# A change to a kernel

A Trainium2 kernel in Tile. Each change is traced through the code before it is run; then its result is given, and at the end why.

## The inputs

From the reference program:

~~~python
D_MODEL = 1024
BATCH = 1
SEQ = 2048
DEPTH = 1
CHUNK = 64
D_MIX = D_MODEL
D_ATT = D_MIX // 2
N_ATT_HEADS = 8
ATT_HEAD_DIM = D_ATT // N_ATT_HEADS
LEFT_CHUNKS = 8
BAND = (LEFT_CHUNKS + 1) * CHUNK
REL_CLIP = 128
D_GLA_V = D_MIX - D_ATT
N_GLA_HEADS = 4
D_GLA_K = D_GLA_V // 2
GLA_HEAD_K = D_GLA_K // N_GLA_HEADS
GLA_HEAD_V = D_GLA_V // N_GLA_HEADS
GLA_LOW_RANK = 16
GLA_TAU = 16.0
D_PLE = 256
LN_EPS = 1e-5
RMS_EPS = 1e-6
DEEPNORM_ALPHA = (2.0 * DEPTH) ** 0.25
DEEPNORM_BETA = (8.0 * DEPTH) ** -0.25
D_IN_PROJ = 4 * D_ATT + 2 * D_GLA_K + 2 * D_GLA_V + GLA_LOW_RANK
kernel_name = "hymba_chunked_attn_gla_deepnorm"
_first_inputs = setup_inputs
_narrow_inputs = setup_inputs
~~~

The reference program's inputs, by name, type and shape:

~~~text
x: float32 [1, 2048, 1024]
p: float32 [1, 1, 2048, 256]
ln_in_g: float32 [1024]
ln_in_b: float32 [1024]
w_in: float32 [1, 1024, 3600]
w_gla_gate: float32 [1, 16, 256]
b_gla_gate: float32 [1, 256]
rel_bias: float32 [1, 8, 257]
gla_norm_g: float32 [1, 4, 128]
w_out: float32 [1, 1024, 1024]
w_ple: float32 [1, 256, 1024]
w_ple_gate: float32 [1, 1024, 1024]
b_ple_gate: float32 [1, 1024]
ln_g: float32 [1, 1024]
ln_b: float32 [1, 1024]
~~~

## The kernel

This version passes the check below. Parts that the changes do not touch are left out, as marked.

~~~python
import heapq
from contextlib import ExitStack
import numpy as np
import concourse.bacc as bacc
import concourse.bass as bass
import concourse.tile as tile
from concourse import mybir
from concourse._compat import with_exitstack
from concourse.bass_utils import run_bass_kernel_spmd
import concourse._compat as _compat
def _quiet(msg, *args, **kwargs):
    kwargs.pop("level", None)
_compat.warn_once_per_call_stack = _quiet
_compat.log.warn_once_per_call_stack = _quiet
try:
    bass.log.warn_once_per_call_stack = _quiet
except Exception:
    pass
F32 = mybir.dt.float32
F32R = mybir.dt.float32r
I32 = mybir.dt.int32
AF = mybir.ActivationFunctionType
OP = mybir.AluOpType
AX = mybir.AxisListType
NEG = -1e30
ALPHA = 2.0 ** 0.25
NU = 61
DELAY = 1
NL = 2
LN_EPS = 1e-5
RMS_EPS = 1e-6
TAU_INV = 1.0 / 16.0
QSCALE = 0.125
@with_exitstack
def hymba_layer_kernel(
    ctx: ExitStack,
    tc: tile.TileContext,
    x: bass.AP,
    p: bass.AP,
    wi: bass.AP,
    wv: bass.AP,
    wo: bass.AP,
    wpg: bass.AP,
    wple: bass.AP,
    vec: bass.AP,
    lnrow: bass.AP,
    relr: bass.AP,
    wgate: bass.AP,
    out: bass.AP,
):
    nc = tc.nc
    seq = x.shape[0]
    NSB = seq // 1024
    base = ctx.enter_context(tc.tile_pool(name="base", bufs=1))
    pool_w = ctx.enter_context(tc.tile_pool(name="pool_w", bufs=8))
    pool_r = ctx.enter_context(tc.tile_pool(name="pool_r", bufs=2))
    pool_u = ctx.enter_context(tc.tile_pool(name="pool_u", bufs=NU))
    pool_p = ctx.enter_context(tc.tile_pool(name="pool_p", bufs=5))
    pool_t = ctx.enter_context(tc.tile_pool(name="pool_t", bufs=4))
    small = ctx.enter_context(tc.tile_pool(name="small", bufs=4))
    dram = ctx.enter_context(tc.tile_pool(name="dram", bufs=1, space=bass.MemoryType.DRAM))
    pproj = ctx.enter_context(tc.tile_pool(name="pproj", bufs=2, space=bass.MemoryType.PSUM))
    ptp = ctx.enter_context(tc.tile_pool(name="ptp", bufs=1, space=bass.MemoryType.PSUM))
    def U(name, dt=F32):
        return pool_u.tile([128, 512], dt, name=name, tag="u")
# ... lines 66 to 69 left out
    def defer(n, fn, heap=pend):
        clock["n"] += 1
        heapq.heappush(heap, (clock["t"] + n, clock["n"], fn))
    def run_pend(limit, heap=pend):
        while heap and heap[0][0] <= limit:
            heapq.heappop(heap)[2]()
    def step(sd):
        try:
            w = next(sd["gen"])
            sd["due"] += (1 if w is None else w) * sd["scale"]
            sd["done"] += 1
            if sd["done"] == sd["limit"]:
                sd["over"] = True
        except StopIteration:
            sd["over"] = True
    def tick():
        clock["t"] += 1
        run_pend(clock["t"])
        run_pend(clock["t"], lazy)
        for sd in list(sides):
            while not sd["over"] and sd["due"] <= clock["t"]:
                step(sd)
    def set_side(gen, scale=1.0, delay=0.0, limit=None, carry=False):
        sides.append({"gen": gen, "scale": scale, "due": clock["t"] + 1 + delay, "done": 0,
                      "limit": limit, "over": False, "carry": carry})
    def end_sides(every=False):
        for sd in list(sides):
            while not sd["over"] and (every or not sd["carry"]):
                step(sd)
        sides[:] = [sd for sd in sides if not sd["over"]]
    def end_pend():
        run_pend(1 << 60)
# ... lines 102 to 104 left out
    ident = base.tile([128, 128], F32, name="ident")
    anti = base.tile([128, 128], F32, name="anti")
    jp = U("jp", I32)[:, 0:128]
    nc.gpsimd.iota(jp, pattern=[[1, 128]], base=0, channel_multiplier=-1)
    nc.gpsimd.tensor_scalar(ident, jp, 0.0, None, op0=OP.is_equal)
    nc.vector.tensor_scalar(anti, jp, 0.0, None, op0=OP.is_lt)
    nc.vector.memset(anti[64:128, 0:64], 0.0)
    vecs = base.tile([128, 30], F32, name="vecs")
    nc.sync.dma_start(vecs, vec)
    lng, lnb = vecs[:, 0:8], vecs[:, 8:16]
    gnorm, bgate = vecs[:, 24:28], vecs[:, 28:30]
    hbpg = base.tile([128, 8], F32, name="hbpg")
    nc.vector.tensor_scalar(hbpg, vecs[:, 16:24], 0.5, None, op0=OP.mult)
    nhalf = base.tile([128, 8], F32, name="nhalf")
    nc.vector.memset(nhalf, -0.5)
    state = [[base.tile([128, 128], F32, name=f"st{s}_{i}") for i in range(2)] for s in range(2)]
    for s in range(2):
        nc.vector.memset(state[s][0], 0.0)
    wgt = base.tile([128, 256], F32R, name="wgt")
    def copy_split(src, hi, lo, lo_eng):
        nc.vector.tensor_copy(hi, src)
        lo_eng.tensor_tensor(lo, src, hi.bitcast(F32), op=OP.subtract)
    def rstd_of(var, eps, n):
        v1 = small.tile([128, 4], F32, name="v1")
        nc.vector.tensor_scalar(v1[:, :n], var, eps, None, op0=OP.add)
        r = small.tile([128, 4], F32, name="rstd")
        nc.gpsimd.tensor_tensor(r[:, :n], v1[:, :n], nhalf[:, :n], op=OP.pow)
        return r
    def x_load(sb, g, blocks=range(4)):
        xs = []
        for b in blocks:
            t0 = sb * 1024 + g * 512 + b * 128
            xs.append([U("x"), U("x")])
            for hf in range(2):
                nc.sync.dma_start(xs[-1][hf], x[t0:t0 + 128, hf * 512:(hf + 1) * 512])
        return xs
    def pair_stat(sts):
        mv = small.tile([128, 2, 2], F32, name="bmv2")
        for b, st in enumerate(sts):
            nc.vector.bn_aggr(mv[:, b, :], st)
        return mv, rstd_of(mv[:, :, 1], LN_EPS, 2)
    def pair_nm(mv, r):
        nm = small.tile([128, 2], F32, name="nmr2")
        nc.vector.scalar_tensor_tensor(nm, mv[:, :, 0], -1.0, r[:, 0:2], op0=OP.mult, op1=OP.mult)
        return nm
    def x_stat(xs, blocks):
        sts = []
        for b in blocks:
            st = small.tile([128, 2, 6], F32, name="bst")
            for i, h in enumerate(xs[b]):
                nc.vector.bn_stats(st[:, i, :], h)
            sts.append(st)
            yield
        mr = pair_stat(sts)
        yield
        nm = pair_nm(*mr)
        yield mr[1], nm
    def x_half(t, r, nm, b, eng):
        if eng is nc.scalar:
            nc.scalar.activation(t, t, AF.Identity, bias=nm[:, b:b + 1], scale=r[:, b:b + 1])
        else:
            eng.tensor_scalar(t, t, r[:, b:b + 1], nm[:, b:b + 1], op0=OP.mult, op1=OP.add)
    def x_norm(xs, on_act=False):
        for b in range(4):
            st = small.tile([128, 2, 6], F32, name="bst")
            for i, h in enumerate(xs[b]):
                nc.vector.bn_stats(st[:, i, :], h)
            mv = small.tile([128, 2], F32, name="bmv")
            nc.vector.bn_aggr(mv, st)
            r = rstd_of(mv[:, 1:2], LN_EPS, 1)
            yield
            if on_act:
                nm = small.tile([128, 1], F32, name="nmr")
                nc.vector.scalar_tensor_tensor(nm, mv[:, 0:1], -1.0, r[:, 0:1], op0=OP.mult, op1=OP.mult)
            for t in xs[b]:
                if on_act:
                    nc.scalar.activation(t, t, AF.Identity, bias=nm, scale=r[:, 0:1])
                else:
                    nc.vector.tensor_scalar(t, t, mv[:, 0:1], r[:, 0:1], op0=OP.subtract, op1=OP.mult)
            yield
    def ln_T(g, xs, pst, blocks=range(4)):
        c0 = blocks[0] * 128
        c = slice(c0, c0 + 128 * len(blocks))
        for k in range(8):
            ps = pst()
            for b in blocks:
                nc.tensor.transpose(ps[:, b * 128:(b + 1) * 128],
                                    xs[b][k // 4][:, (k % 4) * 128:(k % 4 + 1) * 128], ident)
            t = U("t")
            nc.scalar.activation(t[:, c], ps[:, c], AF.Identity, bias=lnb[:, k:k + 1], scale=lng[:, k:k + 1])
            if c0 == 0:
                hT_hi[k][g] = U("hh", F32R)
                hT_lo[k][g] = U("hl", F32R)
            copy_split(t[:, c], hT_hi[k][g][:, c], hT_lo[k][g][:, c],
                       nc.vector if k % 2 or len(blocks) < 4 else nc.gpsimd)
            yield
    order = []
    wt = {}
    def w_tile(pool, dt, i, name, tag="w"):
        n = order[i].shape[1] * order[i].shape[2]
        return pool.tile([128, 1088], dt, name=name, tag=tag)[:, 0:n].rearrange(
            "p (k c) -> p k c", c=order[i].shape[2])
    def w_load(i, pool=pool_r, tag="r"):
        if i >= len(order) or i in wt:
            return
        wt[i] = w_tile(pool, F32, i, "wraw", tag)
        nc.sync.dma_start(wt[i], order[i])
    def w_split(i, part=None):
        if i not in wt or isinstance(wt[i], tuple) and len(wt[i]) == 2:
            return
        if part != "lo":
            raw = wt[i]
            hi = w_tile(pool_w, F32R, i, "whi")
            if part == "act":
                nc.scalar.activation(hi, raw, AF.Copy)
            else:
                nc.vector.tensor_copy(hi, raw)
            wt[i] = (raw, hi, None)
        if part in (None, "lo"):
            raw, hi, _ = wt[i]
            lo = w_tile(pool_w, F32R, i, "wlo")
            nc.gpsimd.tensor_tensor(lo, raw, hi.bitcast(F32), op=OP.subtract)
            wt[i] = (hi, lo)
    def w_next(i):
        w_split(i)
        w_load(i + 2)
    def w_done(i):
        del wt[i]
        defer(DELAY, lambda: w_next(i + 4), lazy)
    def gemm(i, ks, c0, rhs, evac, last, cols=slice(0, 512), ps=None, lo_last=False):
        w_split(i)
        hi, lo = wt[i]
        if ps is None:
            ps = pproj.tile([128, 512], F32, name="proj")
        n = 3 * ks
        j = 0
        job = [[(k, hi, 0), (k, hi, 1), (k, lo, 0)] for k in range(ks)]
        if lo_last:
            job = [j[:2] for j in job] + [j[2:] for j in job]
# ... lines 244 to 251 left out
        if evac:
            defer(1, lambda: evac(ps))
    def h_rhs(g):
        return lambda k: (hT_hi[k][g], hT_lo[k][g])
    AQ, AK, AV, AG, GQ, GK, GV, GG = 0, 4, 8, 12, 16, 18, 20, 24
    for sb in range(NSB):
# ... lines 258 to 267 left out
    def take(n):
        c = cur[0]
        cur[0] += n
        return list(range(c, c + n))
    def load_rows():
        rows = []
        for i in range(2):
            for hf in range(2):
                t = pool_p.tile([128, 640], F32, name="rows", tag="p")
                nc.sync.dma_start(t[:, 0:512], bass.AP(
                    tensor=lnrow.tensor, offset=lnrow.offset + i * 1024 + hf * 512,
                    ap=[[0, 128], [1, 512]]))
                rows.append(t[:, 0:512])
        return rows
    def ln_store(sb, g, b, hf, y, rows, eng, mul=None):
        (mul or nc.vector).tensor_tensor(y, y, rows[hf], op=OP.mult)
        eng.tensor_tensor(y, y, rows[2 + hf], op=OP.add)
        ln_put(sb, g, b, hf, y)
    def ln_put(sb, g, b, hf, y):
        t0 = sb * 1024 + g * 512 + b * 128
        nc.sync.dma_start(out[t0:t0 + 128, hf * 512:(hf + 1) * 512], y)
    def ln_out(sb, g, rows, ys, pst):
        for b in range(4):
            st = small.tile([128, 2, 6], F32, name="bst")
            pss = []
            for hf in range(2):
                ps = pst()
                for k in range(4):
                    nc.tensor.transpose(ps[:, k * 128:(k + 1) * 128],
                                        ys[hf * 4 + k][:, b * 128:(b + 1) * 128], ident)
                nc.vector.bn_stats(st[:, hf, :], ps)
                pss.append(ps)
                yield
            mv = small.tile([128, 2], F32, name="bmv")
            nc.vector.bn_aggr(mv, st)
            nm = small.tile([128, 1], F32, name="nmu")
            nc.vector.tensor_scalar(nm, mv[:, 0:1], -1.0, None, op0=OP.mult)
            y = [U("ysb"), U("ysb")]
            for hf in range(2):
                nc.scalar.activation(y[hf], pss[hf], AF.Identity, bias=nm)
            r = rstd_of(mv[:, 1:2], LN_EPS, 1)
            yield
            yield
            for hf in range(2):
                nc.vector.scalar_tensor_tensor(y[hf], y[hf], r[:, 0:1], rows[hf],
                                               op0=OP.mult, op1=OP.mult)
                nc.gpsimd.tensor_tensor(y[hf], y[hf], rows[2 + hf], op=OP.add)
                ln_put(sb, g, b, hf, y[hf])
            yield
    def ln_last(sb, g, rows, ys, pst):
        st = [small.tile([128, 8, 6], F32, name="bst8") for _ in range(4)]
        y = [[U("ysb"), U("ysb")] for _ in range(4)]
        pss = {}
        def part(b, ks, ps):
            c = lambda k: slice(k % 4 * 128, k % 4 * 128 + 128)
            for k in ks:
                nc.tensor.transpose(ps[:, c(k)], ys[k][:, b * 128:(b + 1) * 128], ident)
            for k in ks:
                nc.vector.bn_stats(st[b][:, k, :], ps[:, c(k)])
        sc = {}
        def scale(b0):
            mv, r = pair_stat(st[b0:b0 + 2])
            nm = pair_nm(mv, r)
            for b in range(2):
                sc[b0 + b] = mv[:, b, 0:1], r[:, b:b + 1], nm[:, b:b + 1]
        def norm(b, hf):
            src = pss[b] if hf else y[b][0]
            nc.scalar.activation(y[b][hf], src, AF.Identity, bias=sc[b][2], scale=sc[b][1])
        def fin(b, hf, eng, mul=None):
            norm(b, hf)
            ln_store(sb, g, b, hf, y[b][hf], rows, eng, mul)
        def fin_v(b, hf):
            src = pss[b] if hf else y[b][0]
            t = y[b][hf]
            nc.vector.scalar_tensor_tensor(t, src, sc[b][0], rows[hf], op0=OP.subtract, op1=OP.mult)
            nc.vector.scalar_tensor_tensor(t, t, sc[b][1], rows[2 + hf], op0=OP.mult, op1=OP.add)
            ln_put(sb, g, b, hf, t)
        for b in range(4):
            ps = pst(0)
            part(b, range(4), ps)
            nc.scalar.activation(y[b][0], ps, AF.Copy)
            yield 3
        yield 2
        for b in range(2):
            pss[b] = pst(0)
            part(b, range(4, 6), pss[b])
            yield 1
        yield 9
        for b in range(2):
            part(b, range(6, 8), pss[b])
            yield 1.5
        scale(0)
        yield 3
        fin(0, 1, nc.gpsimd)
        fin(0, 0, nc.gpsimd)
        yield 1
        for b in range(2, 4):
            pss[b] = pst(b - 2)
            part(b, range(4, 6), pss[b])
        fin(1, 0, nc.gpsimd, nc.gpsimd)
        yield 3.5
        fin(1, 1, nc.gpsimd)
        yield 2
        yield 100
        for b in range(2, 4):
            part(b, [6], pss[b])
        for b in range(2, 4):
            part(b, [7], pss[b])
        scale(2)
        fin_v(2, 1)
        fin_v(3, 1)
        norm(3, 0)
        norm(2, 0)
        ln_store(sb, g, 2, 0, y[2][0], rows, nc.vector)
        ln_store(sb, g, 3, 0, y[3][0], rows, nc.gpsimd, nc.gpsimd)
    def silu_evac(ps, k, g, first):
        t = U("t")
        nc.scalar.activation(t, ps, AF.Tanh, scale=0.5)
        if first:
            mix[k][g] = U("mix")
            nc.vector.scalar_tensor_tensor(mix[k][g], t, 1.0, ps, op0=OP.add, op1=OP.mult)
        else:
            nc.vector.scalar_tensor_tensor(t, t, 1.0, ps, op0=OP.add, op1=OP.mult)
            nc.vector.scalar_tensor_tensor(mix[k][g], t, 0.5, mix[k][g], op0=OP.mult, op1=OP.mult)
    Fd = dram.tile([8, 128, 768], F32, name="relrows")
    khist = dram.tile([4, 2, 128, 512], F32, name="khist")
    vhist = dram.tile([2, 4, 2, 2, 128, 512], F32, name="vhist")
    def rel_load():
        ext = pool_t.tile([128, 6, 256], F32, name="ext", tag="t").rearrange("p a b -> p (a b)")[0:8, 0:768]
        nc.sync.dma_start(ext[:, 511:767], relr[:, 0:256])
        return ext
    def rel_rows(ext):
        nc.vector.memset(ext[:, 767:768], 0.0)
        nc.vector.tensor_copy(ext[:, 0:511], ext[:, 511:512].to_broadcast([8, 511]))
        nc.scalar.dma_start(Fd, ext[:, None, :].to_broadcast([8, 128, 768]))
    def gla_phase(sb):
        es = ExitStack()
        gps = es.enter_context(tc.tile_pool(name="glaps", bufs=1, space=bass.MemoryType.PSUM))
        glrT = [U("glrT", F32R), U("glrT", F32R)]
        for t in glrT:
            nc.gpsimd.memset(t.bitcast(F32), 0.0)
        antib = anti.bitcast(I32)[:, None, :].to_broadcast([128, 2, 128])
        att = []
        ps_tp = lambda: ptp.tile([128, 512], F32, name="tp")
        ps_kv = lambda: gps.tile([128, 512], F32, name="kvp")
        ins = {}
        def ev_q(u):
            def ev(ps):
                ins[u, "q"] = U("gq")
                nc.scalar.activation(ins[u, "q"], ps, AF.Copy, scale=QSCALE)
            return ev
        def ev_k(u):
            def ev(ps):
                ins[u, "k"] = U("gk")
                nc.scalar.activation(ins[u, "k"], ps, AF.Copy)
            return ev
        def gemm_v(i, u, b0, lo_last=False, last=False):
            g = u % 2
            w_split(i)
            w_split(i + 1)
            nw = max(256, order[i].shape[2])
            W = [wt[i + n] if nw > 256 else [t.rearrange("p (k a) c -> p k (a c)", a=2) for t in wt[i + n]]
# ... lines 430 to 435 left out
            for b in (b0, b0 + 1):
                if nw > 256 or b == b0:
                    ps = pproj.tile([128, 512], F32, name="proj")
                c0 = 0 if nw > 256 else b % 2 * 256
                job = [[(k, hT_hi, 0), (k, hT_lo, 0), (k, hT_hi, 1)] for k in range(8)]
                if lo_last:
# ... lines 442 to 449 left out
                if nw > 256:
                    defer(1, lambda ps=ps, b=b: ev_vg(ps, u, b))
            if last:
                w_done(i)
                w_done(i + 1)
            if nw == 256:
                v = ins[u, "v"][b0 // 2].rearrange("p b c -> p (b c)")
                defer(1, lambda: nc.scalar.activation(v, ps, AF.Copy))
        def ev_vg(ps, u, b):
            v, gl = ins[u, "v"][b // 2][:, b % 2, :], ins[u, "g"]
            nc.scalar.activation(v, ps[:, 0:256], AF.Copy)
            nc.scalar.activation(gl[:, b * 16:b * 16 + 16], ps[:, 256:272], AF.Copy)
            if b == 3:
                defer(3, lambda: ev_g(u % 2, gl))
        def ev_g(g, gl):
            p2 = ps_kv()
            for b in range(4):
                nc.tensor.transpose(p2[0:16, b * 128:(b + 1) * 128], gl[:, b * 16:b * 16 + 16], ident)
            hl = glrT[g]
            nc.scalar.activation(hl[0:16, :], p2[0:16, :], AF.Copy)
            nc.scalar.activation(hl[64:80, :], p2[0:16, :], AF.Copy)
            nc.vector.tensor_tensor(hl[32:48, :], p2[0:16, :], hl[0:16, :].bitcast(F32), op=OP.subtract)
        def state_split(s, i):
            for h in range(2):
                r, c = slice(64 * h, 64 * h + 64), slice(128 * h, 128 * h + 128)
                copy_split(state[s][i][r, :], sd[i][0][r, c], sd[i][1][r, c], nc.vector)
        def unit(s, g):
# ... lines 477 to 479 left out
            eL, en, L, qf, kf, kd, qp = (U(n) for n in ("eL", "en", "L", "qf", "kf", "kd", "qp"))
            b3 = lambda t: t.rearrange("p (b t) -> p b t", b=4)
            def heads(dst, e, eng):
                for h in range(2):
                    r = slice(64 * h, 64 * h + 64)
                    eng.tensor_tensor(dst[r, :, h, :], b3(q)[r], b3(e)[r], op=OP.mult)
            c8 = lambda t: t.rearrange("p (c t) -> p c t", t=64)
            c42 = lambda t: t.rearrange("p (b c t) -> p b c t", c=2, t=64)
            z = ps_kv()
            nc.tensor.matmul(z, lhsT=wgt[:, s * 128:(s + 1) * 128], rhs=glrT[g], start=True, stop=True)
            bg = bgate[:, s:s + 1]
            yield 1
            nc.scalar.activation(eL, z, AF.Abs, bias=bg)
            nc.scalar.activation(eL, eL, AF.Exp, scale=-1.0)
            vh = [U("gvh", F32R).rearrange("p (b c) -> p b c", c=256) for _ in range(2)]
            vl = [U("gvl", F32R).rearrange("p (b c) -> p b c", c=256) for _ in range(2)]
            for i in range(2):
                copy_split(v[i], vh[i], vl[i], nc.gpsimd)
            nc.vector.tensor_scalar(en, z, bg, 0.0, op0=OP.add, op1=OP.min)
            yield 2
            nc.scalar.activation(eL, eL, AF.Ln, bias=1.0)
            yield 2.2
            nc.vector.tensor_tensor(en, en, eL, op=OP.subtract)
            nc.vector.tensor_tensor_scan(L, mask, en, 0.0, OP.mult, OP.add)
            yield 1.5
            nc.scalar.activation(eL, L, AF.Exp, scale=TAU_INV)
            nc.scalar.activation(en, L, AF.Exp, scale=-TAU_INV)
            Le = c42(L)[:, :, :, 63]
            W = small.tile([128, 4, 2], F32, name="W")
            nc.vector.tensor_tensor(W[:, :, 0], Le[:, :, 0], Le[:, :, 1], op=OP.add)
            nc.vector.tensor_copy(W[:, :, 1], Le[:, :, 1])
            dA = small.tile([128, 4, 2], F32, name="dA")
            yield 1.2
            kn = pool_t.tile([128, 6, 256], F32, name="kn", tag="t").rearrange(
                "p a b -> p (a b)")[:, 0:768].rearrange("p (b a t) -> p b a t", b=4, a=3)
            nc.vector.tensor_tensor(c42(kd), W[:, :, :, None].to_broadcast([128, 4, 2, 64]), c42(L),
                                    op=OP.subtract)
            nc.vector.tensor_tensor(kn[:, :, 1, :], Le[:, :, 0:1].to_broadcast([128, 4, 64]),
                                    c42(L)[:, :, 0, :], op=OP.subtract)
            nc.scalar.activation(dA[:, :, 0], W[:, :, 0], AF.Exp, scale=TAU_INV)
            nc.scalar.activation(dA[:, :, 1], Le[:, :, 0], AF.Exp, scale=TAU_INV)
            heads(qd[0], eL, nc.vector)
            nc.gpsimd.tensor_tensor(qf, q, eL, op=OP.mult)
            yield 1.5
            nc.scalar.activation(kn[:, :, 1, :], kn[:, :, 1, :], AF.Exp, scale=TAU_INV)
            nc.scalar.activation(kd, kd, AF.Exp, scale=TAU_INV)
            nc.vector.tensor_tensor(kn[:, :, 0:3:2, :], c42(k), c42(en), op=OP.mult)
            heads(qd[1], en, nc.gpsimd)
            yield 1.5
            nc.vector.tensor_tensor(kn[:, :, 1, :], kn[:, :, 1, :], c42(k)[:, :, 0, :], op=OP.mult)
            nc.vector.tensor_tensor(kd, kd, k, op=OP.mult)
            nc.gpsimd.tensor_tensor(kf, k, eL, op=OP.mult)
            yield 1.5
            nc.vector.tensor_copy(c42(qp)[:, :, 0, :], c42(qf)[:, :, 0, :])
            nc.vector.tensor_tensor(c42(qp)[:, :, 1, :], c42(qf)[:, :, 1, :],
                                    dA[:, :, 1:2].to_broadcast([128, 4, 64]), op=OP.mult)
            qs = U("qsh", F32R), U("qsl", F32R)
            copy_split(qp, *qs, nc.gpsimd)
            if g == 0:
                state_split(s, 0)
# ... lines 540 to 543 left out
            nc.scalar.activation(kdT[0], p2, AF.Copy)
            nc.vector.tensor_tensor(kdT[1], p2, kdT[0].bitcast(F32), op=OP.subtract)
            yield 2
            def scores(bp):
                C, N = [gps.tile([128, 2, 2, 128], F32, name=f"CN{i}") for i in range(2)]
# ... lines 549 to 556 left out
                C = C.rearrange("p b a (h t) -> p b a h t", h=2)
                for h in range(2):
                    A = att[bp][:, h]
# ... lines 560 to 563 left out
            def mid(bp):
                for bb in range(2):
# ... lines 566 to 578 left out
                    for h in range(2):
                        r = slice(64 * h, 64 * h + 64)
                        nc.vector.scalar_tensor_tensor(sn[r, :], so[r, :], dA[r, b, 0:1],
                                                       kvp[r, h * 128:(h + 1) * 128], op0=OP.mult, op1=OP.add)
                    if g == 0 or b < 3:
                        state_split(s, (b + 1) % 2)
# ... lines 585 to 589 left out
            O = [gps.tile([128, 4, 128], F32, name=f"O{h}") for h in range(2)]
# ... lines 591 to 593 left out
        def tail(s, g, O):
# ... lines 595 to 599 left out
            for h in range(2):
                ss = small.tile([128, 4], F32, name="ss")
                nc.vector.tensor_reduce(ss, sq[h], axis=AX.X, op=OP.add)
                nc.vector.tensor_scalar(ss, ss, 1.0 / 128.0, None, op0=OP.mult)
                rs.append(rstd_of(ss, RMS_EPS, 4))
            yield 3
            for h in range(2):
# ... lines 607 to 609 left out
            for h in range(2):
                p2 = gps.tile([128, 4, 128], F32, name=f"O{h}").rearrange("p a b -> p (a b)")
# ... lines 612 to 620 left out
        def four(idx, s, g):
            u = 2 * s + g
            for b0 in (0, 2):
                gemm_v(idx[0], u, b0, last=(g == 1 and b0 == 2))
            gemm(idx[2], 8, 0, h_rhs(g), ev_q(u), g == 1)
            gemm(idx[3], 8, 0, h_rhs(g), ev_k(u), g == 1)
        def head(idx):
            names = ("O0", "O1", "tp")
            n = [0]
            def bank():
                n[0] += 1
                m = names[n[0] % 3]
                return ps_tp() if m == "tp" else gps.tile([128, 4, 128], F32, name=m).rearrange(
                    "p a b -> p (a b)")
            pss = [gps.tile([128, 4, 128], F32, name=f"CN{i}").rearrange("p a b -> p (a b)")
                    for i in range(2)]
            lo, hi = slice(0, 256), slice(256, 512)
            E = mybir.EngineType
            xs = edge["x0"]
            def side():
                yield from ln_T(0, xs, bank, range(2, 4))
                for b0 in (0, 2):
                    for v in x_stat(edge["x"], (b0, b0 + 1)):
                        pass
                    yield
                    for b in range(2):
                        for hf in range(2):
                            x_half(edge["x"][b0 + b][hf], *v, b, nc.scalar)
                    yield
                wgr = gate.pop()
                for r in (0, 32, 64):
                    r = slice(r, r + 16)
                    nc.vector.tensor_copy(wgt[r, :], wgr[r, :])
                nc.vector.tensor_tensor(wgt[r, :], wgr[r, :], wgt[r, :].bitcast(F32), op=OP.subtract)
                rel_rows(edge.pop("ext"))
                for _ in ln_T(1, edge["x"], bank):
                    yield 2
            with tc.manual_schedule(engines={E.DVE, E.Activation, E.Pool}):
                st = x_stat(xs, (0, 1))
                for _ in range(3):
                    next(st)
                w_split(0, "hi")
                v = next(st)
                w_split(0, "lo")
                for hf, b, eng in ((0, 0, nc.scalar), (0, 1, nc.vector), (1, 0, nc.vector), (1, 1, nc.scalar)):
                    x_half(xs[b][hf], *v, b, eng)
                w_split(1, "act")
                w_split(1, "lo")
                for _ in ln_T(0, xs, bank, range(0, 2)):
                    pass
                w_split(2, "act")
                w_split(2, "lo")
                for v in x_stat(xs, (2, 3)):
                    pass
                w_split(3, "act")
                for hf, b, eng in ((0, 0, nc.scalar), (0, 1, nc.vector), (1, 0, nc.vector), (1, 1, nc.scalar)):
                    x_half(xs[2 + b][hf], *v, b, eng)
                w_split(3, "lo")
                w_load(4)
                w_load(5)
                set_side(side(), delay=8, scale=0.9)
                gemm_v(idx[0], 0, 0, True)
                for m in (2, 3):
                    gemm(idx[m], 8, 0, h_rhs(0), None, False, lo, pss[m - 2], True)
                gemm_v(idx[0], 0, 2)
                for m in (2, 3):
                    gemm(idx[m], 8, 0, h_rhs(0), (ev_q, ev_k)[m - 2](0), False, hi, pss[m - 2])
                end_sides()
                end_pend()
        turn = [0]
        def ps_any():
            turn[0] += 1
            return gps.tile([128, 4, 128], F32, name=("CN0", "CN1", "O0", "O1")[turn[0] % 4]).rearrange(
                "p a b -> p (a b)")
        yield ps_any
        if sb:
            four(a, 0, 0)
        else:
            head(a)
        mask = U("smask")
        nc.gpsimd.memset(mask, 1.0)
        nc.gpsimd.memset(mask.rearrange("p (c t) -> p c t", t=64)[:, :, 0:1], 0.0)
        sd = []
        qd = []
        for i in range(2):
            t = pool_t.tile([128, 6, 256], F32, name="qd", tag="t").rearrange("p a b -> p (a b)")[:, 0:1024]
            nc.gpsimd.memset(t, 0.0)
            qd.append(t.rearrange("p (b h t) -> p b h t", b=4, h=2))
            t = U("sd", F32R)
            nc.gpsimd.memset(t.bitcast(F32), 0.0)
            sd.append((t[:, 0:256], t[:, 256:512]))
            t = U(f"att{i}")
            nc.gpsimd.memset(t, 0.0)
            att.append(t.rearrange("p (h b t) -> p h b t", h=2, b=2))
        end_sides()
# ... lines 716 to 729 left out
        for n in range(2):
            for g in range(2):
                gemm(gg[n], 8, 0, h_rhs(g),
                     lambda ps, n=n, g=g: silu_evac(ps, 4 + n, g, False), g == 1)
        end_sides()
        end_pend()
        def close():
            end_sides(True)
            es.close()
        edge["close"] = close
    def attn_phase(sb):
        es = ExitStack()
        aps = None
        Q = {}
        K = {}
        V = {}
        def ev_q(pr, g):
            def ev(ps):
                qh = [U("qh", F32R), U("qh", F32R)]
                ql = [U("ql", F32R), U("ql", F32R)]
                for h in range(2):
# ... lines 751 to 754 left out
                    for d in (h, 1 - h):
                        o = slice(64 * d, 64 * d + 64)
                        nc.vector.scalar_tensor_tensor(ql[h][o, :], ps[r, :], QSCALE,
                                                       qh[h][r, :].bitcast(F32),
                                                       op0=OP.mult, op1=OP.subtract)
                Q[pr, g] = qh, ql
            return ev
        def ev_k(pr, g):
            def ev(ps):
                for h in range(2):
                    K[pr, g, h] = t = U("k", F32R)
                    r = slice(64 * h, 64 * h + 64)
                    o = slice(64 - 64 * h, 128 - 64 * h)
                    nc.scalar.activation(t[r, :], ps[r, :], AF.Copy)
                    nc.vector.tensor_tensor(t[o, :], ps[r, :], t[r, :].bitcast(F32), op=OP.subtract)
                    if g == 1 and sb + 1 < NSB:
                        nc.sync.dma_start(khist[pr, h], t.bitcast(F32))
            return ev
        def gemm_v(i, pr, g, last):
            w_split(i)
            w_split(i + 1)
            W = [[t.rearrange("p (k a) c -> p k (a c)", a=2) for t in wt[i + n]] for n in range(2)]
            for bp in range(2):
                ps = pproj.tile([128, 512], F32, name="proj")
                for bb in range(2):
                    c = slice((2 * bp + bb) * 128, (2 * bp + bb) * 128 + 128)
                    for k in range(8):
# ... lines 782 to 785 left out
                        if k % 3 == 2 or k == 7:
                            tick()
                defer(1, lambda ps=ps, bp=bp: ev_v(ps, pr, g, bp))
            if last:
                w_done(i)
                w_done(i + 1)
        def ev_v(ps, pr, g, bp):
            p5 = ps.rearrange("p (b e h d) -> p b e h d", b=2, e=2, h=2)
            for e in range(2):
                t = U("v", F32R)
                t4 = t.rearrange("p (b h d) -> p b h d", b=2, h=2)
                nc.scalar.activation(t4[:, :, :, 0:64], p5[:, :, e], AF.Copy)
                nc.vector.tensor_tensor(t4[:, :, :, 64:128], p5[:, :, e],
                                        t4[:, :, :, 0:64].bitcast(F32), op=OP.subtract)
                if e == 0:
                    V[pr, g, bp] = t
                if e or g and sb + 1 < NSB:
                    nc.sync.dma_start(vhist[sb % 2, pr + e, g, bp], t.bitcast(F32))
        def v_load(pr, g, bp):
            V[pr, g, bp] = t = U("v", F32R)
            nc.sync.dma_start(t.bitcast(F32), vhist[(sb if g >= 0 else sb - 1) % 2, pr, g % 2, bp])
        def hist(pr, h):
            if sb == 0:
                return
            K[pr, -1, h] = t = U("k", F32R)
            nc.sync.dma_start(t.bitcast(F32), khist[pr, h])
            v_load(pr, -1, h)
        bias = {}
        def load_bias(pr, h):
            f = Fd[:]
            bias[pr, h] = t = pool_p.tile([128, 640], F32, name="bias", tag="p")
            nc.gpsimd.memset(t[64:128, 0:64], NEG)
            nc.gpsimd.memset(t[0:64, 576:640], NEG)
            for r0 in (0, 64):
                nc.sync.dma_start(t[r0:r0 + 64, r0:r0 + 576], bass.AP(
                    tensor=f.tensor, offset=f.offset + (2 * pr + h) * 128 * 768 + 127 + r0 * 768,
                    ap=[[767, 64], [1, 576]]))
        steps = [(pr, g, h, qp, a) for pr in range(4) for g in range(2) for h in range(2)
                 for qp in range(2) for a in range(2)]
        st = {}
        pts = {}
        pvs = {}
        att = {}
        def blk(n):
            pr, g, h, qp, a = steps[n]
            i = sb * 8 + g * 4 + 2 * qp + a
            return i, min(i, 4) + 1
        def S(n):
            pr, g, h, qp, a = steps[n]
# ... lines 835 to 838 left out
            ps = aps.tile([128, 1024], F32, name="S")
# ... lines 840 to 853 left out
            P = pool_p.tile([128, 640], F32, name="P", tag="p")
            s4 = small.tile([128, 4], F32, name="s4")
            nc.vector.tensor_tensor_reduce(P[:, :ncol], ps[:, 512 - n_prev:512 + n_cur],
                                           bias[pr, h][:, 640 - ncol:640], 1.0, -3e38,
                                           OP.add, OP.max, s4[:, 0:1])
            nc.vector.tensor_scalar(s4[:, 1:2], s4[:, 0:1], -1.0, None, op0=OP.mult)
            nc.scalar.activation(P[:, :ncol], P[:, :ncol], AF.Exp, bias=s4[:, 1:2], scale=1.0,
                                 accum_out=s4[:, 2:3])
            st[n] = (P, s4)
        def norm(n):
            ncol = blk(n)[1] * 128
            P, s4 = st[n]
            nc.vector.reciprocal(s4[:, 3:4], s4[:, 2:3])
            nc.gpsimd.tensor_scalar(P[:, :ncol], P[:, :ncol], s4[:, 3:4], 1.0,
                                    op0=OP.mult, op1=OP.mult)
        def T(n):
            a = steps[n][4]
            i, nkb = blk(n)
            P, _ = st.pop(n)
            if a == 0:
                pts[n // 2] = (pool_t.tile([128, 6, 256], F32R, name="PTh", tag="t"),
                               pool_t.tile([128, 6, 256], F32R, name="PTl", tag="t"))
# ... lines 876 to 879 left out
            for b0 in range(0, nkb, 3):
                nb = min(3, nkb - b0)
                ps = aps.tile([128, 3, 128], F32, name="PT", bufs=2)
# ... lines 883 to 886 left out
                nc.vector.tensor_tensor(Tl[:, ks, cs], ps[:, :nb, :], Th[:, ks, cs].bitcast(F32),
                                        op=OP.subtract)
        def PV(n):
            pr, g, h, qp, _ = steps[n]
            i, _ = blk(n - 1)
            Th, Tl = pts.pop(n // 2)
            if qp == 0:
                pvs[pr, g, h] = aps.tile([128, 512], F32, name="PV")
# ... lines 895 to 898 left out
            for m, (T_, b) in enumerate(jobs):
                c0 = 128 if b == i + 1 else 0
                c1 = 128 if b == i - 4 else 256
                gi, kb = b // 4 - 2 * sb, b % 4
                nc.tensor.matmul(pv[:, qp * 256 + c0:qp * 256 + c1],
                                 lhsT=V[pr, gi, kb // 2][:, kb % 2 * 256 + h * 128:kb % 2 * 256 + h * 128 + 128],
                                 rhs=T_[:, b - k0, c0:c1], start=(m == 0),
                                 stop=(m == len(jobs) - 1))
            if qp == 1:
                fold(pr, g, h)
        def fold(pr, g, h):
            pv = pvs.pop((pr, g, h))
            if h == 0:
                att[pr, g] = U("pvt")
            t = att[pr, g]
            r, o = slice(64 * h, 64 * h + 64), slice(64 - 64 * h, 128 - 64 * h)
            nc.scalar.activation(t[r, :], pv[o, :], AF.Copy)
            nc.vector.tensor_tensor(t[r, :], pv[r, :], t[r, :], op=OP.add)
            if h == 1:
                nc.vector.scalar_tensor_tensor(mix[pr][g], t, 0.5, mix[pr][g],
                                               op0=OP.mult, op1=OP.mult)
                del att[pr, g]
        def attn():
            N = len(steps)
            for n in range(N + 4):
                if 0 <= n - 1 < N:
                    norm(n - 1)
                if n < N:
                    pr, g, h, qp, a = steps[n]
                    if pr % 2 and n % 8 < 2:
                        v_load(pr, g, n % 8)
                    if g == 1 and qp == 1 and a == 1 and pr < 3:
                        S(n)
                        load_bias(pr + 1, h)
                        hist(pr + 1, h)
                    else:
                        S(n)
                yield
# ... lines 937 to 942 left out
        def gate(i, pr, g):
            gemm(i, 8, 0, h_rhs(g), lambda ps: silu_evac(ps, pr, g, True), g == 1)
        for pr in range(4):
            odd = pr % 2
            idx = take(4)
            for g in range(2):
# ... lines 949 to 952 left out
                elif odd and g == 0:
                    set_side(run, limit=16, delay=4, scale=0.85)
                else:
                    set_side(run, limit=16, delay=0.5, scale=0.97)
                if odd and g == 0:
# ... lines 958 to 968 left out
                if aps is None:
                    edge.pop("close")()
                    aps = es.enter_context(tc.tile_pool(name="attnps", bufs=1, space=bass.MemoryType.PSUM))
        gg = take(2)
        set_side(run, scale=0.7, delay=1)
        for g in range(2):
            for n in range(2):
                gemm(gg[n], 8, 0, h_rhs(g),
                     lambda ps, n=n, g=g: silu_evac(ps, 6 + n, g, False), g == 1)
                if n == 1 and g == 0:
                    set_side(mix_split(0), delay=2)
# ... lines 980 to 984 left out
    def mix_split(g):
        for k in (4, 5, 0, 1, 2, 3, 6, 7):
            mh[k][g] = U("mh", F32R)
            if g == 1 and k < 4:
                ml[k][g] = pool_p.tile([128, 640], F32R, name="mlp", tag="p")[:, 0:512]
            else:
                ml[k][g] = U("ml", F32R)
            copy_split(mix[k][g], mh[k][g], ml[k][g], nc.gpsimd if k % 2 else nc.vector)
            yield
    edge = {}
    def out_phase(sb):
        es = ExitStack()
        ops = es.enter_context(tc.tile_pool(name="outps", bufs=1, space=bass.MemoryType.PSUM))
        ps_tq = lambda: ops.tile([128, 512], F32, name="tq", bufs=3)
# ... lines 999 to 1001 left out
        def p_T(g):
            big = lambda name, dt: pool_t.tile([128, 6, 256], dt, name=name, tag="t")
# ... lines 1004 to 1007 left out
            yield
            flat = lambda t: t.rearrange("p a b -> p (a b)")[:, 0:1024]
            h_, l_ = flat(big("pTh", F32R)), flat(big("pTl", F32R))
            for k in range(2):
# ... lines 1012 to 1016 left out
                nc.scalar.activation(h_[:, c], ps, AF.Copy)
                nc.vector.tensor_tensor(l_[:, c], ps, h_[:, c].bitcast(F32), op=OP.subtract)
                pT[k] = (h_[:, c], l_[:, c])
                yield
        def ev_r(s, g):
            def ev(ps):
                t = U("t")
                nc.vector.scalar_tensor_tensor(t, hT_hi[s][g].bitcast(F32), ALPHA, ps,
                                               op0=OP.mult, op1=OP.add)
                nc.vector.scalar_tensor_tensor(t, hT_lo[s][g].bitcast(F32), ALPHA, t,
                                               op0=OP.mult, op1=OP.add)
                nc.scalar.activation(hT_hi[s][g], t, AF.Copy)
                nc.vector.tensor_tensor(hT_lo[s][g], t, hT_hi[s][g].bitcast(F32), op=OP.subtract)
            return ev
        def ev_ple(s):
            def ev(ps):
                ple[s] = U("ple")
                nc.scalar.activation(ple[s], ps, AF.Copy)
            return ev
        def r_sum(s, g):
            y = ys[g][s] = U("y")
            nc.gpsimd.tensor_tensor(y, hT_hi[s][g].bitcast(F32), hT_lo[s][g].bitcast(F32), op=OP.add)
        def ev_y(s, g, cols=slice(0, 512)):
            def ev(ps):
                t = U("t")[:, cols]
                nc.scalar.activation(t, ps[:, cols], AF.Tanh, scale=0.5, bias=hbpg[:, s:s + 1])
                nc.vector.scalar_tensor_tensor(t, t, 1.0, ple[s][:, cols], op0=OP.add, op1=OP.mult)
                if ys[g][s] is not None:
                    y = ys[g][s][:, cols]
                    nc.vector.scalar_tensor_tensor(y, t, 0.5, y, op0=OP.mult, op1=OP.add)
                    return
                y = ys[g][s] = U("y")
                nc.vector.scalar_tensor_tensor(y, t, 0.5, hT_hi[s][g].bitcast(F32),
                                               op0=OP.mult, op1=OP.add)
                nc.vector.tensor_tensor(y, y, hT_lo[s][g].bitcast(F32), op=OP.add)
# ... lines 1052 to 1055 left out
        set_side(p_T(0), scale=3)
# ... lines 1057 to 1065 left out
        for g in range(2):
# ... lines 1067 to 1071 left out
                def side():
                    yield from p_T(1)
                    if nxt:
                        yield from x_norm(xs, True)
                set_side(side(), scale=3)
            else:
                rows = load_rows()
                def side():
                    if nxt:
                        yield from ln_T(0, xs, ps_tq)
                        edge["x"] = x_load(sb + 1, 1)
                    yield from ln_out(sb, 0, rows, ys[0], ps_tq)
                    if nxt:
                        yield from x_norm(edge["x"], True)
                set_side(side(), scale=1.0 if nxt else 1.1)
                if not nxt:
                    bank = lambda n: ptp.tile([128, 512], F32, name="tp") if n else ps_tq()
# ... lines 1089 to 1096 left out
            def half(hf, s):
                c = slice(hf * 256, hf * 256 + 256)
                gemm(idx[s], 8, 0, h_rhs(g), ev_y(s, g, c), hf == 1, c)
            for j in last[:-NL]:
                half(*j)
            E = mybir.EngineType
# ... lines 1103 to 1124 left out
    for sb in range(NSB):
# ... lines 1126 to 1128 left out
            def side(ps_tp=ps_any):
                yield from ln_T(1, edge["x"], ps_tp)
                yield from ln_out(*edge["out"], ps_tp)
            set_side(side(), scale=0.8)
        for _ in gen:
# ... lines 1134 to 1136 left out
_INS = ["x", "p", "wi", "wv", "wo", "wpg", "wple", "vec", "lnrow", "relr", "wgate"]
# ... lines 1138 to 1140 left out
    def slabs(w):
        k, n = w.shape
        return c(w.reshape(k // 128, 128, n // 128, 128).transpose(2, 1, 0, 3))
# ... lines 1144 to 1164 left out
def build(ins, body):
    nc = bacc.Bacc("TRN2", target_bir_lowering=False, num_devices=1)
    args = [nc.dram_tensor(f"in_{n}_dram", ins[n].shape, mybir.dt.from_np(ins[n].dtype),
                           kind="ExternalInput").ap() for n in _INS]
    seq = ins["x"].shape[0]
    o = nc.dram_tensor("out_0_dram", (seq, 1024), F32, kind="ExternalOutput").ap()
    with tile.TileContext(nc) as tc:
        body(tc, *args, o)
    nc.finalize()
    return nc
def kernel(**inputs):
    ins = _layout(inputs)
    nc = build(ins, hymba_layer_kernel)
    r = run_bass_kernel_spmd(nc, [{f"in_{n}_dram": ins[n] for n in _INS}], core_ids=[0])
    return r.results[0]["out_0_dram"].reshape(1, -1, 1024)
~~~

## The check

Each version is built for the chip and then run in the instruction-level simulator with its race detector on. The run must end, and the outputs must be finite and agree with the reference within bounds. A version can fail by a data race, a semaphore race, a deadlock, NaN or inf, wrong values, a read of memory that it has not written, or a refusal by the build. The simulator fills memory that was never written with NaN and refuses most reads of bytes that still belong to an earlier tile. Tile gives a tile its slot at its first write; tiles of one tag take their slots in the order in which the code first writes them, while other ready work may be reordered; a deadlock over slots is found when the kernel is built.

## Change 1, to the kernel above

~~~diff
--- before.py
+++ after.py
@@ -26,7 +26,7 @@
 ALPHA = 2.0 ** 0.25
 NU = 61
 DELAY = 1
-NL = 2
+NL = 8
 LN_EPS = 1e-5
 RMS_EPS = 1e-6
 TAU_INV = 1.0 / 16.0
@@ -142,7 +142,7 @@
         mv = small.tile([128, 2, 2], F32, name="bmv2")
         for b, st in enumerate(sts):
             nc.vector.bn_aggr(mv[:, b, :], st)
-        return mv, rstd_of(mv[:, :, 1], LN_EPS, 2)
+        return mv, rstd_of(mv[:, :len(sts), 1], LN_EPS, len(sts))
     def pair_nm(mv, r):
         nm = small.tile([128, 2], F32, name="nmr2")
         nc.vector.scalar_tensor_tensor(nm, mv[:, :, 0], -1.0, r[:, 0:2], op0=OP.mult, op1=OP.mult)
@@ -336,12 +336,6 @@
         def fin(b, hf, eng, mul=None):
             norm(b, hf)
             ln_store(sb, g, b, hf, y[b][hf], rows, eng, mul)
-        def fin_v(b, hf):
-            src = pss[b] if hf else y[b][0]
-            t = y[b][hf]
-            nc.vector.scalar_tensor_tensor(t, src, sc[b][0], rows[hf], op0=OP.subtract, op1=OP.mult)
-            nc.vector.scalar_tensor_tensor(t, t, sc[b][1], rows[2 + hf], op0=OP.mult, op1=OP.add)
-            ln_put(sb, g, b, hf, t)
         for b in range(4):
             ps = pst(0)
             part(b, range(4), ps)
@@ -366,20 +360,33 @@
             part(b, range(4, 6), pss[b])
         fin(1, 0, nc.gpsimd, nc.gpsimd)
         yield 3.5
-        fin(1, 1, nc.gpsimd)
-        yield 2
+        norm(1, 1)
         yield 100
+        TT = lambda eng, b, hf, i, op: eng.tensor_tensor(y[b][hf], y[b][hf], rows[2 * i + hf], op=op)
         for b in range(2, 4):
             part(b, [6], pss[b])
+        TT(nc.vector, 1, 1, 0, OP.mult)
         for b in range(2, 4):
             part(b, [7], pss[b])
-        scale(2)
-        fin_v(2, 1)
-        fin_v(3, 1)
-        norm(3, 0)
-        norm(2, 0)
-        ln_store(sb, g, 2, 0, y[2][0], rows, nc.vector)
-        ln_store(sb, g, 3, 0, y[3][0], rows, nc.gpsimd, nc.gpsimd)
+        mv, r = pair_stat(st[2:])
+        for b in range(2):
+            nc.vector.scalar_tensor_tensor(y[2 + b][1], pss[2 + b], mv[:, b, 0:1], rows[1],
+                                           op0=OP.subtract, op1=OP.mult)
+        nm = pair_nm(mv, r)
+        TT(nc.gpsimd, 1, 1, 1, OP.add)
+        ln_put(sb, g, 1, 1, y[1][1])
+        for b in (1, 0):
+            nc.scalar.activation(y[2 + b][0], y[2 + b][0], AF.Identity, bias=nm[:, b:b + 1], scale=r[:, b:b + 1])
+        for b in range(2):
+            nc.vector.scalar_tensor_tensor(y[2 + b][1], y[2 + b][1], r[:, b:b + 1], rows[3],
+                                           op0=OP.mult, op1=OP.add)
+            ln_put(sb, g, 2 + b, 1, y[2 + b][1])
+        TT(nc.gpsimd, 3, 0, 0, OP.mult)
+        TT(nc.vector, 2, 0, 0, OP.mult)
+        TT(nc.vector, 2, 0, 1, OP.add)
+        ln_put(sb, g, 2, 0, y[2][0])
+        TT(nc.vector, 3, 0, 1, OP.add)
+        ln_put(sb, g, 3, 0, y[3][0])
     def silu_evac(ps, k, g, first):
         t = U("t")
         nc.scalar.activation(t, ps, AF.Tanh, scale=0.5)
@@ -656,14 +663,18 @@
                 for _ in ln_T(1, edge["x"], bank):
                     yield 2
             with tc.manual_schedule(engines={E.DVE, E.Activation, E.Pool}):
-                st = x_stat(xs, (0, 1))
-                for _ in range(3):
-                    next(st)
-                w_split(0, "hi")
-                v = next(st)
-                w_split(0, "lo")
-                for hf, b, eng in ((0, 0, nc.scalar), (0, 1, nc.vector), (1, 0, nc.vector), (1, 1, nc.scalar)):
-                    x_half(xs[b][hf], *v, b, eng)
+                st = [x_stat(xs, (b,)) for b in range(2)]
+                for _ in range(2):
+                    next(st[0])
+                next(st[1])
+                r, nm = next(st[0])
+                next(st[1])
+                x_half(xs[0][0], r, nm, 0, nc.scalar)
+                x_half(xs[0][1], r, nm, 0, nc.vector)
+                r, nm = next(st[1])
+                x_half(xs[1][0], r, nm, 0, nc.scalar)
+                x_half(xs[1][1], r, nm, 0, nc.vector)
+                w_split(0)
                 w_split(1, "act")
                 w_split(1, "lo")
                 for _ in ln_T(0, xs, bank, range(0, 2)):
~~~

### Trace

**Step 1. The hunks in order.**
- `NL = 2` becomes `NL = 8`. It feeds `for j in last[:-NL]: half(*j)` and perhaps left-out lines of `out_phase`.
- `pair_stat` now returns `rstd_of(mv[:, :len(sts), 1], LN_EPS, len(sts))`. It touches `bmv2` [128,2,2], `v1` and `rstd` [128,4] in `small`. `pair_nm` appears only as context.
- `fin_v` is removed from `ln_last`.
- The end of `ln_last` is rewritten. `fin(1, 1, ...)` splits into `norm(1, 1)` and later multiply and add. `scale(2)` becomes an inline `pair_stat(st[2:])`. It touches `y`, `pss`, `rows` and `out`.
- In `head`, one `x_stat(xs, (0, 1))` becomes two generators over `(b,)`. `x_half` gets index 0 for both blocks, and `w_split(0)` moves after the normalisation.

**Step 2. NL.**
`last` is built on left-out lines, as is the code after `half`, so how the last eight jobs are issued cannot be traced. The printed slice alone shortens the list walked by `half`. No finding can rest here.

**Step 3. The head generators, run by hand.**
`st = [x_stat(xs, (b,)) for b in range(2)]` starts nothing.
- The first `next(st[0])` allocates `bst`, issues two `bn_stats` on `xs[0]` and yields.
- The second leaves the loop, runs `pair_stat(sts)` with one entry and yields.
- `next(st[1])` runs the statistics of `xs[1]`.
- `r, nm = next(st[0])` runs `pair_nm(*mr)` and yields `(mr[1], nm)`, so the unpacking fits.
- `next(st[1])` runs `pair_stat` for block 1, and the next one `pair_nm`.

The yield counts agree with the calls. Two `bst`, two `bmv2` and two `rstd` are in use against `bufs=4`, so slots do not run out here.

**Step 4. What pair_stat writes with one entry.**
`mv = small.tile([128, 2, 2], F32, name="bmv2")` has four columns per partition. `for b, st in enumerate(sts)` runs for b=0 only, so `bn_aggr(mv[:, b, :], st)` writes `mv[:, 0, 0]` and `mv[:, 0, 1]`. Nothing writes `mv[:, 1, :]`.

`rstd_of(mv[:, :1, 1], LN_EPS, 1)` then writes `v1[:, :1]` and `r[:, :1]`. `nhalf[:, :1]` was set by memset. The var slice is [128,1] and matches `v1[:, :1]`. The hunk narrows exactly this read, so within `pair_stat` nothing unwritten is read. Columns 1 to 3 of `r` stay unwritten.

**Step 5. Does pair_nm follow the narrower width?**
Its lines are unchanged: `nm = small.tile([128, 2], ...)` and `nc.vector.scalar_tensor_tensor(nm, mv[:, :, 0], -1.0, r[:, 0:2], op0=OP.mult, op1=OP.mult)`. The first input covers `mv[:, 0, 0]` and `mv[:, 1, 0]`; the second covers `r[:, 0:1]` and `r[:, 1:2]`.

With one entry, `mv[:, 1, 0]` and `r[:, 1]` have no writer under either name. `x_stat` calls `pair_nm(*mr)` without a length, so both new generators reach this instruction.

**Step 6. What do those bytes hold?**
`small` is opened once at kernel level. The first calls that use `bmv2` come from `head`, before `ln_out` or `ln_last`, at `sb` = 0. Whether a left-out startup line calls an earlier statistic is not visible, but even then the new tile's second half is not written by this tile. In a fresh slot the bytes are the simulator's NaN fill; in a reused slot they belong to an earlier tile, and the read is refused.

The product in `nm[:, 1]` is therefore built from unwritten memory on every schedule, since ordering cannot supply a missing writer.

**Step 7. Could it be harmless because the column is unused?**
Both `x_half` calls per block pass `b` = 0, reading `r[:, 0:1]` and `nm[:, 0:1]`, which are right: -mean times rstd. So the bad lane never reaches `xs`, and output values would be correct. The read itself still takes place at an executed VectorE instruction. The check counts a read of unwritten memory as a failure in itself, so the unused lane does not save it.

**Step 8. The other head lines.**
`x_half(xs[0][1], r, nm, 0, nc.vector)` uses `tensor_scalar` with mult and add, with [P,1] scalars of one dtype, as the Trainium skill's VectorE page requires. `w_split(0)` with part None writes `whi` on VectorE, then `wlo` on GpSimd, and leaves `wt[0] = (hi, lo)` as before. The later `x_stat(xs, (2, 3))` has two entries, so its widths are full.

**Step 9. The ln_last tail.**
`norm(1, 1)` reads `pss[1]` and `sc[1]`, set by `scale(0)`, before the `yield 100`. The multiply by `rows[1]` and the add of `rows[3]` follow through `TT(…, 1, 1, 0…)` and `TT(…, 1, 1, 1…)`, and then `ln_put`.

`st[2:]` has two entries, so `mv`, `nm` and columns 0 and 1 of `r` are written there. For `y[2 + b][1]`: (ps − mean)·gamma, then ·rstd + beta. Only `pss[2 + b]` is a PSUM input, so VectorE's limit of one PSUM tensor input from the Trainium skill's PSUM page holds.

For half 0, ScalarE scales by `r` and `nm` columns 1 and 0, followed by `rows[0]` and `rows[2]`. GpSimd takes only SBUF tiles. `fin_v` has no printed caller left. The tail closes.

**Step 10. Weighing.**
One fault is certain: `pair_nm` on single-block statistics reads `mv[:, 1, 0]` and `r[:, 1]`, neither written. It is met at the start of the kernel, in `head`. The forecast is a failure as a read of never-written memory; a report of the same event as NaN on the way is the near alternative, while wrong values are unlikely because the column is dropped.

Verdict before the run: it reads memory that it has not written, or goes out of bounds (chance of passing: 6 in 100).

### Result

The version read memory that it had not written, or went out of bounds.

~~~text
RuntimeError: Attempt to read data for sbuf tensor bmv2_168 (id: 42) accessed memory that's partially uninitialized
~~~

## Trying a fix

Step 5 of the trace found this fault: `bmv2_168` is the `mv` tile of a one-block `x_stat`, written only in `mv[:, 0, :]`, and `pair_nm` reads `mv[:, :, 0]` at both entries. The repair has to give `pair_nm` the block count, for its read of `r[:, 0:2]` too.

~~~diff
--- before.py
+++ after.py
@@ -144,7 +144,7 @@
             nc.vector.bn_aggr(mv[:, b, :], st)
         return mv, rstd_of(mv[:, :len(sts), 1], LN_EPS, len(sts))
-    def pair_nm(mv, r):
+    def pair_nm(mv, r, n=2):
         nm = small.tile([128, 2], F32, name="nmr2")
-        nc.vector.scalar_tensor_tensor(nm, mv[:, :, 0], -1.0, r[:, 0:2], op0=OP.mult, op1=OP.mult)
+        nc.vector.scalar_tensor_tensor(nm[:, 0:n], mv[:, 0:n, 0], -1.0, r[:, 0:n], op0=OP.mult, op1=OP.mult)
         return nm
     def x_stat(xs, blocks):
@@ -158,5 +158,5 @@
         mr = pair_stat(sts)
         yield
-        nm = pair_nm(*mr)
+        nm = pair_nm(*mr, len(sts))
         yield mr[1], nm
     def x_half(t, r, nm, b, eng):
~~~

With one block the instruction reads and writes only column 0, and both `x_half` calls use index 0, so no unwritten byte is reached. Two-block callers keep their full width. No tile or instruction is added. What remains is that `NL = 8` empties or reshapes the job list on left-out lines, and that the new `ln_last` tail has not yet run; either could hide a second fault, though the tail traces cleanly. Chance of passing: 85 in 100.

The patched version passed the check.

The run confirms that the first fault is gone and that the check finds no second one; the patched version was not run on a chip. The patch cures the fault: the bytes without a writer are no longer read. It gives up no overlap and no part of the change, and the two-block callers keep their width, in `ln_last` through the default `n=2` and in `x_stat` through `len(sts)`. The forecast's worry about `NL = 8` was a guess at left-out lines. No run tested either hunk alone.

## Why change 1 failed

The rule comes from the check: a VectorE read of memory that the version has not written, like this one, fails, even where the result is dropped. Before the change every printed caller passed two blocks, which filled both halves. On a chip only the checker's objection remains: the Trainium skill's Vector engine page calls each partition lane an independent pipeline along the free dimension, the operation is elementwise, and `x_half` takes column 0 alone, so the stray column of `nm` reaches nothing (not run).

The trace in hindsight. The forecast was right. Steps 4 and 5 decided it, and both hold. Recounted: three, counting the final yield, is the number of `next` calls each single-block generator takes, and the code makes three for each. Step 7 rightly separates correct values from the illegal read. The result settles step 6's doubt in favour of uninitialized bytes, rather than bytes of an earlier tile. Step 2 left `NL` open because the lines that build `last` are left out; the patched version keeps `NL = 8` and the new `ln_last` tail, and passes.

To carry over. When a helper written for a fixed pair is called with fewer entries, follow every tile it fills to each later reader, including helpers the change leaves alone, and compare columns written with columns read, even where the extra result is dropped.
